# A change to a kernel

A Trainium2 kernel in Tile. Each change is traced through the code before it is run; then its result is given, and at the end why.

## The inputs

From the reference program:

~~~python
D_MODEL = 1024
BATCH = 1
SEQ = 512
DEPTH = 1
MEM_LEN = 256
EPS = 1e-6
MLA_HEADS = 8
Q_LORA = 384
KV_LORA = 256
D_NOPE = 64
D_ROPE = 32
D_QK = D_NOPE + D_ROPE
D_V = 64
MLA_WIDTH = MLA_HEADS * D_V
ROPE_THETA = 10000.0
Q_BLOCK = 128
SSM_GROUPS = 32
SSM_GROUP_CH = 16
SSM_WIDTH = SSM_GROUPS * SSM_GROUP_CH
SSM_STATE = 64
DT_MIN = 1e-3
DT_MAX = 1e-1
X_HEADS = 4
X_HEAD_DIM = 128
X_WIDTH = X_HEADS * X_HEAD_DIM
N_BRANCH = 3
D_FF = 2816
CONV_WIDTH = 3
IN_WIDTH = Q_LORA + KV_LORA + D_ROPE + SSM_WIDTH + X_WIDTH + N_BRANCH * D_MODEL
kernel_name = "hybrid_mla_s5_memxattn_convffn"
~~~

The reference program's inputs, by name, type and shape:

~~~text
x: float32 [1, 512, 1024]
mem: float32 [1, 256, 1024]
positions: int32 [1, 512]
norm_mix_g: float32 [1, 1024]
w_in: float32 [1, 1024, 4768]
q_a_norm_g: float32 [1, 384]
w_q_b: float32 [1, 384, 768]
kv_a_norm_g: float32 [1, 256]
w_kv_b: float32 [1, 256, 1024]
q_norm_g: float32 [1, 96]
k_norm_g: float32 [1, 96]
w_o_mla: float32 [1, 512, 1024]
ssm_lambda_re: float32 [1, 32, 64]
ssm_lambda_im: float32 [1, 32, 64]
ssm_log_dt: float32 [1, 32]
ssm_b_re: float32 [1, 32, 64, 16]
ssm_b_im: float32 [1, 32, 64, 16]
ssm_c_re: float32 [1, 32, 16, 64]
ssm_c_im: float32 [1, 32, 16, 64]
ssm_d: float32 [1, 32, 16]
w_glu: float32 [1, 512, 512]
b_glu: float32 [1, 512]
w_o_ssm: float32 [1, 512, 1024]
mem_norm_g: float32 [1, 1024]
w_mem_kv: float32 [1, 1024, 1024]
xq_norm_g: float32 [1, 128]
xk_norm_g: float32 [1, 128]
w_o_cross: float32 [1, 512, 1024]
b_gate: float32 [1, 3072]
w_out: float32 [1, 1024, 1024]
norm_ffn_g: float32 [1, 1024]
w_up: float32 [1, 1024, 5632]
conv_w: float32 [1, 3, 5632]
conv_b: float32 [1, 5632]
w_down: float32 [1, 2816, 1024]
~~~

## The kernel

This version passes the check below. Parts that the changes do not touch are left out, as marked.

~~~python
from contextlib import ExitStack
import numpy as np
import concourse.bass as bass
import concourse.tile as tile
from concourse import mybir
from concourse._compat import with_exitstack
from concourse.masks import make_identity
F32 = mybir.dt.float32
F32R = mybir.dt.float32r
I32 = mybir.dt.int32
AF = mybir.ActivationFunctionType
ALU = mybir.AluOpType
AX = mybir.AxisListType
D, L, MEM = 1024, 512, 256
KC = D // 128
NT = L // 128
QL, KVL, NOPE, ROPE, DQK, DV, HEADS = 384, 256, 64, 32, 96, 64, 8
SW, XW, XH, XD = 512, 512, 4, 128
DFF = 2816
NFF = DFF // 128
GP = 16
EPS = 1e-6
NK2 = 63
THETA = 10000.0
PV = {}
# ... lines 26 to 31 left out
NPV = _o
def _split_bits(v, bits):
    m, e = np.frexp(v)
    return float(np.ldexp(np.floor(m * 2.0 ** bits) / 2.0 ** bits, e))
TWO_PI = 2.0 * np.pi
P1 = _split_bits(TWO_PI, 12)
P2 = _split_bits(TWO_PI - P1, 12)
P3 = float(np.float32(TWO_PI - P1 - P2))
MAGIC = 12582912.0
PI_LO = 3.1415925
@with_exitstack
def hybrid_layer_kernel(ctx, tc, xT, memT, pos, pv, grow, lam, sbc, dcol, wu, wa, wkr, wqb, wkvb, wglu, wxq, wmem,
                        wg, woa, wob, woc, wout, wup, wdn, outT, dbg=None):
    nc = tc.nc
    V, S, P, T = nc.vector, nc.scalar, nc.gpsimd, nc.tensor
    cp = ctx.enter_context(tc.tile_pool(name="const", bufs=1))
    k8p = ctx.enter_context(tc.tile_pool(name="k8", bufs=4))
    k2p = ctx.enter_context(tc.tile_pool(name="k2", bufs=NK2))
    smp = ctx.enter_context(tc.tile_pool(name="sml", bufs=24))
    wrp = ctx.enter_context(tc.tile_pool(name="wr", bufs=3))
    wsp = ctx.enter_context(tc.tile_pool(name="ws", bufs=3))
    psp = ctx.enter_context(tc.tile_pool(name="ps", bufs=1, space=bass.MemoryType.PSUM))
    cnt = [0]
    def nm(b):
        cnt[0] += 1
        return f"{b}_{cnt[0]}"
    def k8(shape, dt=F32, b="k8"):
        return k8p.tile(shape, dt, tag="k8", name=nm(b))
    def k2(shape, dt=F32, b="k2"):
        return k2p.tile(shape, dt, tag="k2", name=nm(b))
    def sml(shape, b="sm"):
        return smp.tile(shape, F32, tag="sml", name=nm(b))
    def cst(shape, dt=F32, b="c"):
        n = nm(b)
        return cp.tile(shape, dt, tag=n, name=n)
    PSB = {"mm": 3, "sc": 2, "tr": 2, "sm": 1}
    def ps(tag, shape=None):
        return psp.tile(shape or [128, 512], F32, tag=tag, name=nm("ps" + tag), bufs=PSB[tag])
    def tt(out, a, b, op, eng=None):
        (eng or V).tensor_tensor(out, a, b, op=op)
    def mul(out, a, b, eng=None):
        tt(out, a, b, ALU.mult, eng)
    def add(out, a, b, eng=None):
        tt(out, a, b, ALU.add, eng)
    def sub(out, a, b, eng=None):
        tt(out, a, b, ALU.subtract, eng)
    def ts(out, a, s1, s2, o0, o1, eng=None):
        (eng or V).tensor_scalar(out, a, s1, s2, op0=o0, op1=o1)
    def split(hi, lo, src, scale=None):
        if scale is None:
            S.activation(hi, src, AF.Copy)
            sub(lo, src, hi.bitcast(F32))
        else:
            S.activation(hi, src, AF.Copy, scale=scale)
            V.scalar_tensor_tensor(lo, src, scale, hi.bitcast(F32), op0=ALU.mult, op1=ALU.subtract)
    def rsqrt(out, in_, n):
        P.tensor_tensor(out, in_, mhalf[:, :n], op=ALU.pow)
    def bc(ap, shape):
        return ap.to_broadcast(shape)
    def wunit(src, cols):
        r = wrp.tile([128, 1024], F32, tag="wr", name=nm("wr"))
        nc.sync.dma_start(r[:, :cols], src)
        s = wsp.tile([128, 2, 1024], F32R, tag="ws", name=nm("ws"))
        split(s[:, 0, :cols], s[:, 1, :cols], r[:, :cols])
        return s
    def mm3(out, lh, ll, rh, rl, start, stop):
        T.matmul(out, lh, rh, start=start, stop=False)
        T.matmul(out, lh, rl, start=False, stop=False)
        T.matmul(out, ll, rh, start=False, stop=stop)
    pvt = cst([128, NPV], b="pv")
    nc.gpsimd.dma_start(pvt, pv)
    def pc(name, i=0):
        return pvt[:, PV[name] + i:PV[name] + i + 1]
    ones = cst([128, 1], b="ones")
    V.memset(ones, 1.0)
    mhalf = cst([128, 32], b="mhalf")
    V.memset(mhalf, -0.5)
    idt = cst([128, 128], b="idt")
    make_identity(nc, idt)
    idr = cst([128, 128], F32R, b="idr")
    V.tensor_copy(idr, idt)
    mtmp = k2([128, 128], b="mtmp")
    P.memset(mtmp, 0.0)
    P.affine_select(out=mtmp, in_=mtmp, compare_op=ALU.is_ge, fill=-1e30, base=0, pattern=[[-1, 128]],
                    channel_multiplier=1)
    maskr = cst([128, 128], F32R, b="maskr")
    V.tensor_copy(maskr, mtmp)
    xs = [[k2([128, L], F32R, b="xs") for _ in range(KC)] for _ in range(2)]
    acc = k2([128, L], b="accx")
    ups = [ps("mm"), ps("mm"), ps("mm"), ps("sc")]
    us = []
    for kc in range(KC):
        xc = k2([128, L], b="xc")
        nc.sync.dma_start(xc, xT[:, kc])
        if kc % 2 == 0:
            us.append(wunit(wu[:, kc:kc + 2].rearrange("p k n -> p (k n)"), 1024))
        split(xs[0][kc], xs[1][kc], xc, scale=pc("norm_mix_g", kc))
        if kc == 0:
            S.activation(acc, xc, AF.Square)
        else:
            sq = k2([128, L], b="sqx")
            S.activation(sq, xc, AF.Square)
            add(acc, acc, sq, P)
        u = us[kc // 2]
        w = slice((kc % 2) * 512, (kc % 2) * 512 + 512)
        for s in range(4):
            mm3(ups[s], xs[0][kc][:, s::4], xs[1][kc][:, s::4], u[:, 0, w], u[:, 1, w], kc == 0, kc == KC - 1)
    pm = ps("sm")
    for t in range(4):
        T.matmul(pm[:, t:t + 1], acc[:, t * 128:(t + 1) * 128], ones, start=True, stop=True)
        T.matmul(pm[:, 4 + t:5 + t], acc[:, t::4], ones, start=True, stop=True)
    mx = cst([128, 8], b="mx")
    ts(mx, pm[:, :8], 1.0 / D, EPS, ALU.mult, ALU.add)
    rx = cst([128, 8], b="rx")
    rsqrt(rx, mx, 8)
    ex = cst([128, 4], b="ex")
    ts(ex, mx[:, :4], EPS, None, ALU.mult, ALU.bypass)
    def bcast_rows(dst, r):
        pb = ps("mm")
        for t in range(4):
            T.matmul(pb[:, t * 128:(t + 1) * 128], bc(r[:, t:t + 1], [128, 128]), idt, start=True, stop=True)
        V.tensor_copy(dst, pb)
    rB = cp.tile([128, L], F32, tag="rB", name="rB")
    bcast_rows(rB, rx)
    UA = [k2([128, 4, 4, 32], b="UA") for _ in range(4)]
    for s in range(4):
        for g in range(4):
            S.activation(UA[g][:, :, s], ups[s][:, g * 128:(g + 1) * 128].rearrange("p (g c) -> p g c", c=32), AF.Copy,
                         scale=rx[:, 4 + s:5 + s])
    def reduce_angle(a, k, kh):
        ts(k, a, 1.0 / TWO_PI, MAGIC, ALU.mult, ALU.add)
        ts(k, k, -MAGIC, None, ALU.add, ALU.bypass)
        ts(kh, k, 1.0 / 4096.0, MAGIC, ALU.mult, ALU.add)
        ts(kh, kh, -MAGIC, 4096.0, ALU.add, ALU.mult)
        sub(k, k, kh)
        for p in (P1, P2, P3):
            V.scalar_tensor_tensor(a, kh, -p, a, op0=ALU.mult, op1=ALU.add)
            V.scalar_tensor_tensor(a, k, -p, a, op0=ALU.mult, op1=ALU.add)
        ts(k, a, 1.0 / TWO_PI, MAGIC, ALU.mult, ALU.add)
        ts(k, k, -MAGIC, None, ALU.add, ALU.bypass)
        V.scalar_tensor_tensor(a, k, -(P1 + P2), a, op0=ALU.mult, op1=ALU.add)
        V.scalar_tensor_tensor(a, k, -P3, a, op0=ALU.mult, op1=ALU.add)
        ts(a, a, PI_LO, -PI_LO, ALU.min, ALU.max)
    def cmul(dr, di, xr, xi, ar, ai, t1, t2, eng):
        mul(t1, xr, ar, eng)
        mul(t2, xi, ai, eng)
        sub(dr, t1, t2, eng)
        mul(t1, xr, ai, eng)
        mul(t2, xi, ar, eng)
        add(di, t1, t2, eng)
    ss = {}
    def ssm_params():
        lm = cst([128, 3, GP], b="lam")
        nc.gpsimd.dma_start(lm, lam)
        dc = cst([32, GP], b="dcol")
        nc.gpsimd.dma_start(dc, dcol)
        lr, li = lm[:, 0], lm[:, 1]
        w = [cst([128, GP], b="sw") for _ in range(15)]
        dt, mag, th, k, kh, sn, cs, ar, ai, er, den, fr, fi, t1, m4 = w
        S.activation(dt, lm[:, 2], AF.Exp)
        mul(mag, lr, dt)
        S.activation(mag, mag, AF.Exp)
        mul(th, li, dt)
        reduce_angle(th, k, kh)
        S.activation(sn, th, AF.Sin)
        S.activation(cs, th, AF.Sin, scale=0.5)
        mul(cs, cs, cs)
        ts(cs, cs, -2.0, 1.0, ALU.mult, ALU.add)
        mul(ar, mag, cs)
        mul(ai, mag, sn)
        ts(er, ar, -1.0, None, ALU.add, ALU.bypass)
        mul(den, lr, lr)
        mul(t1, li, li)
        add(den, den, t1)
        V.reciprocal(den, den)
        mul(fr, er, lr)
        mul(t1, ai, li)
        add(fr, fr, t1)
        mul(fr, fr, den)
        mul(fi, ai, lr)
        mul(t1, er, li)
        sub(fi, fi, t1)
        mul(fi, fi, den)
        mul(m4, mag, mag)
        mul(m4, m4, m4)
        pw = []
        c, sv = cs, sn
        for i in range(8):
            c2, s2 = cst([128, GP], b="pwc"), cst([128, GP], b="pws")
            mul(t1, sv, sv)
            mul(c2, c, c)
            sub(c2, c2, t1)
            mul(t1, c, sv)
            ts(s2, t1, 2.0, None, ALU.mult, ALU.bypass)
            c, sv = c2, s2
            if i >= 1:
                pw.append((c, sv))
        ss.update(ar=ar, ai=ai, fr=fr, fi=fi, m4=m4, dc=dc, pw=pw)
    def gen_ssm():
        ar, ai, fr, fi, m4, dc, pw = (ss[k] for k in ("ar", "ai", "fr", "fi", "m4", "dc", "pw"))
        yTs = k8([128, 4, L], b="yT")
        ysp = [k8([128, 4, L], F32R, b="ysp") for _ in range(2)]
        ss["y"], ss["ysp"] = yTs, [[t[:, g] for g in range(4)] for t in ysp]
        for g in range(4):
            gs = slice(4 * g, 4 * g + 4)
            def b3(x, n=32):
                return bc(x[:, gs].unsqueeze(2), [128, 4, n])
            U = k2([128, 4, 128], b="U")
            pt = ps("tr", [128, 4, 128])
            for i in range(4):
                T.transpose(pt[:, i], UA[g][:, i].rearrange("p s c -> p (s c)"), idt)
            S.copy(U, pt)
            bt = k2([128, 4, 4, 32], b="bt")
            nc.gpsimd.dma_start(bt, sbc[g])
            tmp = k2([128, 4, 4, 32], b="stmp")
            t1, t2 = tmp[:, 0], tmp[:, 1]
            sh = [128, 4, 4, 32]
            Bp = [k2(sh, b="Bp") for _ in range(2)]
            br, bi, cr, ci = bt[:, 0], bt[:, 1], bt[:, 2], bt[:, 3]
            cmul(Bp[0][:, :, 3], Bp[1][:, :, 3], br, bi, b3(fr), b3(fi), t1, t2, P)
            yield
            for s in (2, 1, 0):
                cmul(Bp[0][:, :, s], Bp[1][:, :, s], Bp[0][:, :, s + 1], Bp[1][:, :, s + 1], b3(ar), b3(ai), t1, t2, P)
            yield
            BT = [k2([128, 4, 128], b="BT") for _ in range(2)]
            for r in range(2):
                pt = ps("tr", [128, 4, 128])
                for i in range(4):
                    T.transpose(pt[:, i], Bp[r][:, i].rearrange("p s c -> p (s c)"), idt)
                S.copy(BT[r], pt)
            G = [k2(sh, b="G") for _ in range(2)]
            cn = tmp[:, 2]
            ts(cn, ci, -1.0, None, ALU.mult, ALU.bypass, P)
            pr, pn = cr, cn
            for t in range(4):
                gr, gn = G[0][:, :, t], G[1][:, :, t]
                mul(t1, pr, b3(ar), P)
                mul(t2, pn, b3(ai), P)
                add(gr, t1, t2, P)
                mul(t1, pn, b3(ar), P)
                mul(t2, pr, b3(ai), P)
                sub(gn, t1, t2, P)
                pr, pn = gr, gn
            yield
            Ks = k2([32, 4, 4, 32], b="Ks")
            pk = ps("tr", [128, 4, 128])
            for i in range(4):
                for r, c0 in ((0, cr), (1, cn)):
                    T.matmul(pk[:32, i, 0:32], Bp[r][:, i, 3], c0[:, i], start=r == 0, stop=r == 1)
                for r in range(2):
                    T.matmul(pk[:32, i, 32:128], Bp[r][:, i, 3], G[r][:, i, 0:3].rearrange("p t c -> p (t c)"),
                             start=r == 0, stop=r == 1)
            S.copy(Ks.rearrange("p g t c -> p g (t c)"), pk[:32])
            dd = tmp[:32, 3]
            mul(dd, bc(idt[:32, None, :32], [32, 4, 32]), bc(dc[:, gs].unsqueeze(2), [32, 4, 32]), P)
            add(Ks[:, :, 0], Ks[:, :, 0], dd, P)
            M = k2(sh, b="M")
            P.memset(M, 0.0)
            for s in range(4):
                V.tensor_copy(M[32 * s:32 * s + 32, :, s:4], Ks[:, :, 0:4 - s])
            yield
            E = [k2([128, 4, 128], b="E") for _ in range(2)]
            te = k2([128, 2, 256], b="te")
            V.memset(E[0][:, :, 0:1], 1.0)
            V.memset(E[1][:, :, 0:1], 0.0)
            for lv in range(7):
                n = 1 << lv
                q = [te[:, i, :4 * n].rearrange("p (g n) -> p g n", n=n) for i in range(2)]
                c, sv = pw[lv]
                cmul(E[0][:, :, n:2 * n], E[1][:, :, n:2 * n], E[0][:, :, 0:n], E[1][:, :, 0:n], b3(c, n), b3(sv, n),
                     q[0], q[1], V)
            yield
            z = [ps("sc", [128, 4, 128]) for _ in range(2)]
            for r in range(2):
                for i in range(4):
                    T.matmul(z[r][:, i], BT[r][:, i], U[:, i], start=True, stop=True)
            zs = [128, 4, 128]
            Er, Ei = E
            a, b, wr, wi = [k2(zs, b="z") for _ in range(4)]
            mul(a, z[0], Er)
            mul(b, z[1], Ei)
            add(wr, a, b)
            mul(a, z[1], Er)
            mul(b, z[0], Ei)
            sub(wi, a, b)
            Y = [a, b]
            for r, w in ((0, wr), (1, wi)):
                for i in range(4):
                    V.tensor_tensor_scan(Y[r][:, i], bc(m4[:, 4 * g + i:4 * g + i + 1], [128, 128]), w[:, i], 0.0,
                                         op0=ALU.mult, op1=ALU.add)
            yield
            X = [k2(zs, b="X") for _ in range(2)]
            t1, t2 = wr, wi
            n = slice(0, 127)
            mul(t1[:, :, n], Y[0][:, :, n], Er[:, :, n])
            mul(t2[:, :, n], Y[1][:, :, n], Ei[:, :, n])
            V.memset(X[0][:, :, 0:1], 0.0)
            sub(X[0][:, :, 1:128], t1[:, :, n], t2[:, :, n])
            mul(t1[:, :, n], Y[0][:, :, n], Ei[:, :, n])
            mul(t2[:, :, n], Y[1][:, :, n], Er[:, :, n])
            V.memset(X[1][:, :, 0:1], 0.0)
            add(X[1][:, :, 1:128], t1[:, :, n], t2[:, :, n])
            yield
            py = ps("sc", [128, 4, 128])
            for i in range(4):
                T.matmul(py[:, i], U[:, i], M[:, i].rearrange("p t c -> p (t c)"), start=True, stop=False)
                T.matmul(py[:, i], X[0][:, i], G[0][:, i].rearrange("p t c -> p (t c)"), start=False, stop=False)
                T.matmul(py[:, i], X[1][:, i], G[1][:, i].rearrange("p t c -> p (t c)"), start=False, stop=True)
            yg = k2([128, 4, 4, 32], b="yg")
            S.activation(yg.rearrange("p t g c -> p g t c"), py.rearrange("p g (t c) -> p g t c", c=32),
                         AF.Gelu_apprx_tanh)
            pt = ps("tr")
            for t in range(4):
                T.transpose(pt[:, t * 128:(t + 1) * 128], yg[:, t].rearrange("p g c -> p (g c)"), idt)
            S.copy(yTs[:, g], pt)
            split(ysp[0][:, g], ysp[1][:, g], yTs[:, g])
            yield
    def dense(w, c0, kn, rhs, out):
        for k in range(kn):
            sl = slice(c0 + k * 128, c0 + k * 128 + 128)
            mm3(out, w[:, 0, sl], w[:, 1, sl], rhs[0][k], rhs[1][k], k == 0, k == kn - 1)
    SB = {}
    def gen_glu():
        o = [[k2([128, L], F32R, b="ssmo") for _ in range(4)] for _ in range(2)]
        SB["ssm"] = o
        for m2 in range(2):
            u = wunit(wglu[m2], 1024)
            for i in range(2):
                m = 2 * m2 + i
                p = ps("mm")
                dense(u, i * 512, 4, ss["ysp"], p)
                sg = k2([128, L], b="sg")
                S.activation(sg, p, AF.Sigmoid, bias=pc("b_glu", m))
                mul(sg, sg, ss["y"][:, m], P)
                split(o[0][m], o[1][m], sg)
            yield
    merged = {}
    def mg(m):
        if m not in merged:
            merged[m] = k2([128, L], b="merged")
        return merged[m]
    def gen_gate(i, sink):
        for m in range(KC):
            p = ps("mm")
            dense(wunit(wg[i * KC + m], 1024), 0, KC, xs, p)
            t = k2([128, L], b="gt")
            mul(t, p, rB)
            o = sink(m)
            S.activation(o, t, AF.Sigmoid, bias=pc("b_gate", i * KC + m))
            yield
    def gen_branch(i, key, w, perm=False, gated=False):
        br = SB[key]
        for m2 in range(4):
            g = {}
            if not gated:
                for j in range(2):
                    m = 2 * m2 + j
                    p = ps("mm")
                    dense(wunit(wg[i * KC + m], 1024), 0, KC, xs, p)
                    t = k2([128, L], b="gt")
                    mul(t, p, rB)
                    S.activation(t, t, AF.Sigmoid, bias=pc("b_gate", i * KC + m))
                    g[m] = t
                    yield
            u = wunit(w[m2], 1024)
            for j in range(2):
                m = 2 * m2 + j
                p = ps("mm")
                dense(u, j * 512, 4, br, p)
                if perm:
                    src = p.rearrange("p (t j) -> p j t", t=4)
                    vw = lambda a: a.rearrange("p (j t) -> p j t", t=4)
                else:
                    src, vw = p, lambda a: a
                if gated:
                    mul(vw(mg(m)), src, vw(mg(m)))
                else:
                    mul(vw(g[m]), src, vw(g[m]))
                    add(mg(m), mg(m), g[m], P)
            yield
    ml = {}
    def gen_stage_a():
        cq = [[k2([128, L], F32R, b="cq") for _ in range(3)] for _ in range(2)]
        ckv = [[k2([128, L], F32R, b="ckv") for _ in range(2)] for _ in range(2)]
        pm = ps("sm")
        sqs = []
        for m in range(5):
            p = ps("mm")
            dense(wunit(wa[m], 1024), 0, KC, xs, p)
            sq = k2([128, L], b="sq")
            S.activation(sq, p, AF.Square)
            if m < 3:
                split(cq[0][m], cq[1][m], p, scale=pc("q_a_g", m))
            else:
                split(ckv[0][m - 3], ckv[1][m - 3], p, scale=pc("kv_a_g", m - 3))
            for t in range(4):
                T.matmul(pm[:, m * 4 + t:m * 4 + t + 1], sq[:, t * 128:(t + 1) * 128], ones, start=True, stop=True)
            yield
        ssq, mcq, mckv, e2, e3 = [cst([128, 4], b="st") for _ in range(5)]
        V.tensor_reduce(ssq, pm[:, 0:12].rearrange("p (m t) -> p t m", t=4), axis=AX.X, op=ALU.add)
        V.scalar_tensor_tensor(mcq, ssq, 1.0 / QL, ex, op0=ALU.mult, op1=ALU.add)
        ts(e2, mcq, EPS * DQK, None, ALU.mult, ALU.bypass)
        V.tensor_reduce(ssq, pm[:, 12:20].rearrange("p (m t) -> p t m", t=4), axis=AX.X, op=ALU.add)
        V.scalar_tensor_tensor(mckv, ssq, 1.0 / KVL, ex, op0=ALU.mult, op1=ALU.add)
        pi = k2([128, L], I32, b="pi")
        nc.gpsimd.dma_start(pi, pos)
        ang, ka, kb = k2([128, L], b="ang"), k2([128, L], b="ka"), k2([128, L], b="kb")
        V.tensor_copy(ang, pi)
        ts(ang, ang, pc("inv_freq"), None, ALU.mult, ALU.bypass)
        reduce_angle(ang, ka, kb)
        tq = k2([128, L], b="tq")
        V.memset(tq[0:64], 1.0)
        S.activation(ka[64:96], ang[64:96], AF.Sin, scale=0.5)
        mul(ka[64:96], ka[64:96], ka[64:96])
        ts(tq[64:96], ka[64:96], -2.0, 1.0, ALU.mult, ALU.add)
        S.activation(tq[96:128], ang[96:128], AF.Sin)
        ts(tq[96:128], tq[96:128], pc("sign")[96:128], None, ALU.mult, ALU.bypass)
        pt = ps("tr", [128, 4, 128])
        for t in range(4):
            T.transpose(pt[:, t], tq[:, t * 128:(t + 1) * 128], idt)
        ttok = k2([128, 4, 64], b="ttok")
        S.copy(ttok, pt[:, :, 64:128])
        gq = cst([128, 1], b="gq")
        mul(gq, pc("q_g"), pc("k_nope_g"))
        ts(tq, tq, gq, None, ALU.mult, ALU.bypass)
        yield
        p = ps("mm")
        u = wunit(wkr, 256)
# ... lines 460 to 462 left out
        kr = k2([32, L], b="kr")
        S.copy(kr, p[:32])
        pt = ps("tr", [128, 4, 128])
        for t in range(4):
            T.transpose(pt[:, t, 0:32], kr[:, t * 128:(t + 1) * 128], idt[:32, :32])
        krt = k2([128, 4, 32], b="krt")
        V.tensor_copy(krt, pt[:, :, 0:32])
        sqk = k2([128, 4, 32], b="sqk")
        mul(sqk, krt, krt)
        skr = cst([128, 4], b="skr")
        V.tensor_reduce(skr, sqk, axis=AX.X, op=ALU.add)
        gr = cst([128, 64], b="grow")
        nc.gpsimd.dma_start(gr, grow)
        ke = k2([128, 4, 64], b="ke")
        for o, i in ((0, 0), (32, 16), (48, 0)):
            n = 32 if o == 0 else 16
            mul(ke[:, :, o:o + n], krt[:, :, i:i + n], bc(gr[:, None, o:o + n], [128, 4, n]))
        mul(ke, ke, ttok)
        Rk = cst([128, 4, 32], b="Rk")
        add(Rk, ke[:, :, 0:32], ke[:, :, 32:64])
        rat, ak, svk, qr = [cst([128, 4], b="st") for _ in range(4)]
        V.reciprocal(rat, mx[:, 0:4])
        mul(rat, rat, mckv)
        mul(ak, rat, skr)
        ts(ak, ak, 1.0 / DQK, None, ALU.mult, ALU.bypass)
        V.scalar_tensor_tensor(ak, mckv, EPS, ak, op0=ALU.mult, op1=ALU.add)
# ... lines 489 to 493 left out
    V.memset(phalf, 0.5)
    def softmax(sc, n, scale, width):
        nmx = sml([128, n], b="nmx")
        V.tensor_reduce(nmx, sc, axis=AX.X, op=ALU.max, negate=True)
# ... lines 498 to 500 left out
        sm = sml([128, n], b="sum")
# ... lines 502 to 509 left out
    def gen_mla():
        at = [[k2([128, L], F32R, b="at") for _ in range(4)] for _ in range(2)]
        SB["mla"] = at
        cq, ckv, tq = ml["cq"], ml["ckv"], ml["tq"]
        for hp in range(4):
# ... lines 515 to 540 left out
            pm = ps("sm")
# ... lines 542 to 558 left out
                pt = ps("tr")
# ... lines 560 to 568 left out
            for hh in range(2):
                qh, ql, kh, kl = qk[hh]
                PT = [k8([128, 13, 128], F32R, b="PT") for _ in range(2)]
# ... lines 572 to 578 left out
                    pt = ps("tr")
# ... lines 580 to 592 left out
    xa = {}
    def gen_mem():
        pm = ps("sm")
        am = k2([128, MEM], b="am")
# ... lines 597 to 647 left out
            pt = ps("tr", [128, 2, MEM])
# ... lines 649 to 656 left out
    def gen_cross():
        gx = cst([128, 1], b="gx")
        mul(gx, pc("xq_g"), pc("xk_g"))
        ex128 = cst([128, 4], b="ex128")
        ts(ex128, ex, float(XD), None, ALU.mult, ALU.bypass)
        o = [[k2([128, L], F32R, b="xo") for _ in range(XH)] for _ in range(2)]
        SB["cross"] = o
        kT, vx = xa["kT"], xa["vx"]
        for h in range(XH):
            p = ps("mm")
            dense(wunit(wxq[h], 1024), 0, KC, xs, p)
            sq = k2([128, L], b="sqx")
            S.activation(sq, p, AF.Square)
            pm = ps("sm")
            for t in range(4):
                T.matmul(pm[:, t:t + 1], sq[:, t * 128:(t + 1) * 128], ones, start=True, stop=True)
            q = [k2([128, L], F32R, b="xq") for _ in range(2)]
            split(q[0], q[1], p, scale=gx)
            mq, sc = sml([128, 4], b="mqx"), sml([128, 4], b="scx")
            add(mq, pm[:, 0:4], ex128)
            rsqrt(sc, mq, 4)
            yield
            PT = [k8([128, 2, L], F32R, b="PTx") for _ in range(2)]
            kh, kl = kT[h // 2][0][:, h % 2], kT[h // 2][1][:, h % 2]
            for q2 in range(2):
                pscore = ps("sc", [128, 2, MEM])
                for i in range(2):
                    qs = slice((2 * q2 + i) * 128, (2 * q2 + i + 1) * 128)
                    mm3(pscore[:, i], q[0][:, qs], q[1][:, qs], kh, kl, True, True)
                e = softmax(pscore, 2, sc[:, 2 * q2:2 * q2 + 2], MEM)
                pt = ps("tr", [128, 2, 256])
                for mt_ in range(2):
                    for i in range(2):
                        T.transpose(pt[:, mt_, i * 128:(i + 1) * 128], e[:, i, mt_ * 128:(mt_ + 1) * 128], idt)
                split(PT[0][:, :, q2 * 256:(q2 + 1) * 256], PT[1][:, :, q2 * 256:(q2 + 1) * 256], pt)
            yield
            po = ps("mm")
            for mt_ in range(2):
                vs = slice(h * 128, (h + 1) * 128)
                mm3(po, vx[0][mt_][:, vs], vx[1][mt_][:, vs], PT[0][:, mt_], PT[1][:, mt_], mt_ == 0, mt_ == 1)
            split(o[0][h], o[1][h], po)
            yield
    def w_out_ffn():
# ... lines 700 to 704 left out
        for m in range(KC):
# ... lines 706 to 716 left out
            else:
                sq = k2([128, L], b="sq2")
                S.activation(sq, xm, AF.Square)
                add(acc2, acc2, sq, P)
        pm = ps("sm")
        for t in range(4):
            T.matmul(pm[:, t:t + 1], acc2[:, t * 128:(t + 1) * 128], ones, start=True, stop=True)
        m2, r2 = cst([128, 4], b="st"), cst([128, 4], b="st")
        ts(m2, pm[:, 0:4], 1.0 / D, EPS, ALU.mult, ALU.add)
        rsqrt(r2, m2, 4)
        r2B = cp.tile([128, L], F32, tag="rB", name="r2B")
        bcast_rows(r2B, r2)
        act = [[], []]
        big = [k8([128, 4, L], F32R, b="act") for _ in range(4)]
        for j in range(NFF):
            for r in range(2):
                act[r].append(big[2 * r + j // 4][:, j % 4] if j < 8 else k2([128, L], F32R, b="act"))
            y = []
            for half in range(2):
                b = half * NFF + j
                p = ps("mm")
                dense(wunit(wup[2 * j + half], 1024), 0, KC, hs, p)
                z = k2([128, L], b="z")
                mul(z, p, r2B)
                c = k2([128, L], b="cv")
                S.activation(c, z, AF.Identity, bias=pc("conv_b", b), scale=pc("conv_w", 2 * 44 + b))
                V.scalar_tensor_tensor(c[:, 1:], z[:, :L - 1], pc("conv_w", 44 + b), c[:, 1:], op0=ALU.mult,
                                       op1=ALU.add)
                V.scalar_tensor_tensor(c[:, 2:], z[:, :L - 2], pc("conv_w", b), c[:, 2:], op0=ALU.mult,
                                       op1=ALU.add)
                y.append(c)
            S.activation(y[0], y[0], AF.Silu)
            mul(y[0], y[0], y[1], P)
            split(act[0][j], act[1][j], y[0])
        for m in range(KC):
            p = ps("mm")
# ... lines 753 to 756 left out
                    mm3(p, u[:, 0, sl], u[:, 1, sl], act[0][k], act[1][k], k == 0, k == NFF - 1)
            o = k2([128, L], b="o")
            add(o, p, x1[m])
            nc.sync.dma_start(outT[m], o)
    def adv(g, n=1):
        for _ in range(n):
            if next(g, "end") == "end":
                return False
        return True
    def run(g):
        while adv(g):
            pass
    ssm_params()
    sg = gen_ssm()
    sa = gen_stage_a()
    while adv(sa):
        adv(sg, 2)
    g1 = gen_gate(1, mg)
    while adv(g1):
        adv(sg, 2)
    run(sg)
    run(gen_glu())
    run(gen_branch(1, "ssm", wob, perm=True, gated=True))
    run(gen_mem())
    run(gen_cross())
    ma, fl = gen_mla(), gen_branch(2, "cross", woc)
    while adv(ma):
        adv(fl)
    run(fl)
    run(gen_branch(0, "mla", woa))
    w_out_ffn()
def _pack(w):
    k, m = w.shape
    return np.ascontiguousarray(
        w.reshape(k // 128, 128, m // 128, 128).transpose(2, 1, 0, 3).reshape(m // 128, 128, k))
def _pairs(p):
    n, q, k = p.shape
    return np.ascontiguousarray(p.reshape(n // 2, 2, q, k).transpose(0, 2, 1, 3).reshape(n // 2, q, 2 * k))
def _rows(w):
    k, n = w.shape
    return np.ascontiguousarray(w.reshape(k // 128, 128, n).transpose(1, 0, 2))
def _cols(v):
    return np.asarray(v).reshape(-1, 128).T
def _layout(inp):
    a = {k: np.asarray(v) for k, v in inp.items()}
# ... lines 802 to 804 left out
    o = {}
    o["xT"] = _rows(np.ascontiguousarray(w["x"].T))
    o["memT"] = _rows(np.ascontiguousarray(w["mem"].T))
    o["pos"] = np.ascontiguousarray(np.broadcast_to(w["positions"][None, :], (128, L)))
    swp = np.concatenate([np.arange(16, 32), np.arange(0, 16)])
    qg, kg = w["q_norm_g"], w["k_norm_g"]
    inv = (THETA ** (-np.arange(0, ROPE, 2, dtype=np.float64) / ROPE)).astype(f)
    freq = np.concatenate([np.zeros(64, f), inv, inv, inv, inv])
    sign = np.concatenate([np.ones(96, f), -np.ones(16, f), np.ones(16, f)])
    cols = [_cols(w["norm_mix_g"]), _cols(w["q_a_norm_g"]), _cols(w["kv_a_norm_g"]), _cols(w["mem_norm_g"]),
            _cols(w["b_gate"]), _cols(w["b_glu"]), _cols(w["norm_ffn_g"]), _cols(w["conv_w"].reshape(-1)),
            _cols(w["conv_b"]), _cols(w["xq_norm_g"]), _cols(w["xk_norm_g"]),
            _cols(np.concatenate([qg, qg[64:][swp]])), _cols(np.concatenate([kg[:64], np.ones(64, f)])),
            freq[:, None], sign[:, None]]
    o["pv"] = np.ascontiguousarray(np.concatenate(cols, 1))
    o["grow"] = np.ascontiguousarray(np.broadcast_to(np.concatenate([kg[64:], kg[64:][swp]])[None], (128, 64)))
    def gpn(v):
        return v.reshape(GP, 2 * 64).T
    ldt = np.repeat(w["ssm_log_dt"], 64)
    o["lam"] = np.ascontiguousarray(
        np.stack([gpn(w["ssm_lambda_re"]), gpn(w["ssm_lambda_im"]), gpn(ldt)], 1))
    sbc = np.zeros((2, 64, 4, GP, 2, 16), f)
    for i, n in enumerate(("ssm_b_re", "ssm_b_im", "ssm_c_re", "ssm_c_im")):
        v = w[n]
        if i >= 2:
            v = v.transpose(0, 2, 1)
        v = v.reshape(GP, 2, 64, 16)
        for g in range(2):
            sbc[g, :, i, :, g, :] = v[:, g].transpose(1, 0, 2)
    o["sbc"] = np.ascontiguousarray(sbc.reshape(128, 4, 4, 4, 32).transpose(2, 0, 1, 3, 4))
    o["dcol"] = np.ascontiguousarray(w["ssm_d"].reshape(GP, 32).T)
    o["wu"] = _rows(win[:, 672:1184])
    o["wa"] = _pack(win[:, :640])
    o["wkr"] = np.ascontiguousarray(_rows(win[:, 640:672]).reshape(128, 256))
    wq = w["w_q_b"].reshape(QL, HEADS, DQK)
    wq = np.concatenate([wq, wq[:, :, 64:][:, :, swp]], 2).reshape(QL, HEADS * 128)
    o["wqb"] = _pairs(_pack(wq))
    wk = w["w_kv_b"].reshape(KVL, 4, 2, 2, 64).transpose(0, 1, 3, 2, 4).reshape(2, 128, 4, 256)
    o["wkvb"] = np.ascontiguousarray(wk.transpose(2, 1, 0, 3).reshape(4, 128, 512))
    o["wglu"] = _pairs(_pack(w["w_glu"]))
    o["wxq"] = _pack(win[:, 1184:1696])
    o["wmem"] = np.ascontiguousarray(
        w["w_mem_kv"].reshape(4, 2, 128, 2, 512).transpose(3, 0, 2, 1, 4).reshape(8, 128, 1024))
    o["wg"] = _pack(win[:, 1696:])
    o["woa"] = _pairs(_pack(w["w_o_mla"]))
    o["wob"] = _pairs(_pack(w["w_o_ssm"]))
    o["woc"] = _pairs(_pack(w["w_o_cross"]))
    o["wout"] = _pack(w["w_out"])
    up = _pack(w["w_up"])
    o["wup"] = np.ascontiguousarray(np.stack([up[:NFF], up[NFF:]], 1).reshape(2 * NFF, 128, 1024))
    o["wdn"] = _pack(w["w_down"])
    return o
def kernel(**inputs):
    import concourse.bacc as _bacc
    from concourse.bass_utils import run_bass_kernel_spmd as _run
    arrays = {f"in_{k}_dram": v for k, v in _layout(inputs).items()}
    nc = _bacc.Bacc("TRN2", target_bir_lowering=False, num_devices=1)
    args = [nc.dram_tensor(k, v.shape, mybir.dt.from_np(v.dtype), kind="ExternalInput").ap()
            for k, v in arrays.items()]
    args.append(nc.dram_tensor("out_0_dram", (KC, 128, L), F32, kind="ExternalOutput").ap())
    with tile.TileContext(nc) as tc:
        hybrid_layer_kernel(tc, *args)
    r = _run(nc, [arrays], core_ids=[0])
    got = r.results[0]["out_0_dram"]
    return np.ascontiguousarray(got.reshape(D, L).T).reshape(1, L, D)
~~~

## The check

Each version is built for the chip and then run in the instruction-level simulator with its race detector on. The run must end, and the outputs must be finite and agree with the reference within bounds. A version can fail by a data race, a semaphore race, a deadlock, NaN or inf, wrong values, a read of memory that it has not written, or a refusal by the build. The simulator fills memory that was never written with NaN and refuses most reads of bytes that still belong to an earlier tile. Tile gives a tile its slot at its first write; tiles of one tag take their slots in the order in which the code first writes them, while other ready work may be reordered; a deadlock over slots is found when the kernel is built.

## Change 1, to the kernel above

~~~diff
--- before.py
+++ after.py
@@ -61,6 +61,8 @@
         return k2p.tile(shape, dt, tag="k2", name=nm(b))
     def sml(shape, b="sm"):
         return smp.tile(shape, F32, tag="sml", name=nm(b))
+    def sml32(shape, b):
+        return smp.tile(shape, F32, tag="s32", name=nm(b), bufs=2)
     def cst(shape, dt=F32, b="c"):
         n = nm(b)
         return cp.tile(shape, dt, tag=n, name=n)
@@ -153,11 +155,9 @@
         V.tensor_copy(dst, pb)
     rB = cp.tile([128, L], F32, tag="rB", name="rB")
     bcast_rows(rB, rx)
-    UA = [k2([128, 4, 4, 32], b="UA") for _ in range(4)]
+    UA = k8([128, GP, 4, 32], b="UA")
     for s in range(4):
-        for g in range(4):
-            S.activation(UA[g][:, :, s], ups[s][:, g * 128:(g + 1) * 128].rearrange("p (g c) -> p g c", c=32), AF.Copy,
-                         scale=rx[:, 4 + s:5 + s])
+        S.activation(UA[:, :, s], ups[s].rearrange("p (g c) -> p g c", c=32), AF.Copy, scale=rx[:, 4 + s:5 + s])
     def reduce_angle(a, k, kh):
         ts(k, a, 1.0 / TWO_PI, MAGIC, ALU.mult, ALU.add)
         ts(k, k, -MAGIC, None, ALU.add, ALU.bypass)
@@ -229,60 +229,71 @@
         ss.update(ar=ar, ai=ai, fr=fr, fi=fi, m4=m4, dc=dc, pw=pw)
     def gen_ssm():
         ar, ai, fr, fi, m4, dc, pw = (ss[k] for k in ("ar", "ai", "fr", "fi", "m4", "dc", "pw"))
+        bt = k8([128, 8, GP, 16], b="bt")
+        nc.gpsimd.dma_start(bt[:, 0:4], sbc)
+        Bp, G = k8([128, 2, GP, 4, 16], b="Bp"), k8([128, 2, GP, 4, 16], b="G")
+        br, bi, cr, ci = (bt[:, i] for i in range(4))
+        t1, t2, cn = bt[:, 4], bt[:, 5], bt[:, 6]
+        def b16(x):
+            return bc(x.unsqueeze(2), [128, GP, 16])
+        cmul(Bp[:, 0, :, 3], Bp[:, 1, :, 3], br, bi, b16(fr), b16(fi), t1, t2, V)
+        for s in (2, 1, 0):
+            cmul(Bp[:, 0, :, s], Bp[:, 1, :, s], Bp[:, 0, :, s + 1], Bp[:, 1, :, s + 1], b16(ar), b16(ai), t1, t2, V)
+        yield
+        ts(cn, ci, -1.0, None, ALU.mult, ALU.bypass, P)
+        t1, t2 = ci, bt[:, 7]
+        pr, pn = cr, cn
+        for t in range(4):
+            gr, gn = G[:, 0, :, t], G[:, 1, :, t]
+            mul(t1, pr, b16(ar), P)
+            mul(t2, pn, b16(ai), P)
+            add(gr, t1, t2, P)
+            mul(t1, pn, b16(ar), P)
+            mul(t2, pr, b16(ai), P)
+            sub(gn, t1, t2, P)
+            pr, pn = gr, gn
+        yield
+        U = []
+        for g in range(4):
+            pt = ps("tr", [128, 4, 128])
+            for i in range(4):
+                T.transpose(pt[:, i], UA[:, 4 * g + i].rearrange("p s c -> p (s c)"), idt)
+            U.append(k2([128, 4, 128], b="U"))
+            S.copy(U[g], pt)
+        yield
+        def pad(src, n):
+            d = k2([128, 4 * n, 2, 16], b="pad")
+            P.memset(d, 0.0)
+            for h in range(2):
+                S.copy(d[64 * h:64 * h + 64, :, h], src[64 * h:64 * h + 64])
+            return d.rearrange("p (g n) h c -> p g n (h c)", n=n)
         yTs = k8([128, 4, L], b="yT")
-        ysp = [k8([128, 4, L], F32R, b="ysp") for _ in range(2)]
-        ss["y"], ss["ysp"] = yTs, [[t[:, g] for g in range(4)] for t in ysp]
+        ss["y"] = yTs
         for g in range(4):
             gs = slice(4 * g, 4 * g + 4)
-            def b3(x, n=32):
+            def b3(x, n):
                 return bc(x[:, gs].unsqueeze(2), [128, 4, n])
-            U = k2([128, 4, 128], b="U")
-            pt = ps("tr", [128, 4, 128])
-            for i in range(4):
-                T.transpose(pt[:, i], UA[g][:, i].rearrange("p s c -> p (s c)"), idt)
-            S.copy(U, pt)
-            bt = k2([128, 4, 4, 32], b="bt")
-            nc.gpsimd.dma_start(bt, sbc[g])
-            tmp = k2([128, 4, 4, 32], b="stmp")
-            t1, t2 = tmp[:, 0], tmp[:, 1]
             sh = [128, 4, 4, 32]
-            Bp = [k2(sh, b="Bp") for _ in range(2)]
-            br, bi, cr, ci = bt[:, 0], bt[:, 1], bt[:, 2], bt[:, 3]
-            cmul(Bp[0][:, :, 3], Bp[1][:, :, 3], br, bi, b3(fr), b3(fi), t1, t2, P)
-            yield
-            for s in (2, 1, 0):
-                cmul(Bp[0][:, :, s], Bp[1][:, :, s], Bp[0][:, :, s + 1], Bp[1][:, :, s + 1], b3(ar), b3(ai), t1, t2, P)
-            yield
+            Bd = [pad(Bp[:, r, gs].rearrange("p g s c -> p (g s) c"), 4) for r in range(2)]
+            Gd = [pad(G[:, r, gs].rearrange("p g s c -> p (g s) c"), 4) for r in range(2)]
+            Cd = [pad(x[:, gs], 1) for x in (cr, cn)]
             BT = [k2([128, 4, 128], b="BT") for _ in range(2)]
             for r in range(2):
                 pt = ps("tr", [128, 4, 128])
                 for i in range(4):
-                    T.transpose(pt[:, i], Bp[r][:, i].rearrange("p s c -> p (s c)"), idt)
+                    T.transpose(pt[:, i], Bd[r][:, i].rearrange("p s c -> p (s c)"), idt)
                 S.copy(BT[r], pt)
-            G = [k2(sh, b="G") for _ in range(2)]
-            cn = tmp[:, 2]
-            ts(cn, ci, -1.0, None, ALU.mult, ALU.bypass, P)
-            pr, pn = cr, cn
-            for t in range(4):
-                gr, gn = G[0][:, :, t], G[1][:, :, t]
-                mul(t1, pr, b3(ar), P)
-                mul(t2, pn, b3(ai), P)
-                add(gr, t1, t2, P)
-                mul(t1, pn, b3(ar), P)
-                mul(t2, pr, b3(ai), P)
-                sub(gn, t1, t2, P)
-                pr, pn = gr, gn
             yield
             Ks = k2([32, 4, 4, 32], b="Ks")
             pk = ps("tr", [128, 4, 128])
             for i in range(4):
-                for r, c0 in ((0, cr), (1, cn)):
-                    T.matmul(pk[:32, i, 0:32], Bp[r][:, i, 3], c0[:, i], start=r == 0, stop=r == 1)
                 for r in range(2):
-                    T.matmul(pk[:32, i, 32:128], Bp[r][:, i, 3], G[r][:, i, 0:3].rearrange("p t c -> p (t c)"),
+                    T.matmul(pk[:32, i, 0:32], Bd[r][:, i, 3], Cd[r][:, i, 0], start=r == 0, stop=r == 1)
+                for r in range(2):
+                    T.matmul(pk[:32, i, 32:128], Bd[r][:, i, 3], Gd[r][:, i, 0:3].rearrange("p t c -> p (t c)"),
                              start=r == 0, stop=r == 1)
             S.copy(Ks.rearrange("p g t c -> p g (t c)"), pk[:32])
-            dd = tmp[:32, 3]
+            dd = sml32([32, 4, 32], b="dd")
             mul(dd, bc(idt[:32, None, :32], [32, 4, 32]), bc(dc[:, gs].unsqueeze(2), [32, 4, 32]), P)
             add(Ks[:, :, 0], Ks[:, :, 0], dd, P)
             M = k2(sh, b="M")
@@ -292,19 +303,19 @@
             yield
             E = [k2([128, 4, 128], b="E") for _ in range(2)]
             te = k2([128, 2, 256], b="te")
-            V.memset(E[0][:, :, 0:1], 1.0)
-            V.memset(E[1][:, :, 0:1], 0.0)
+            P.memset(E[0][:, :, 0:1], 1.0)
+            P.memset(E[1][:, :, 0:1], 0.0)
             for lv in range(7):
                 n = 1 << lv
                 q = [te[:, i, :4 * n].rearrange("p (g n) -> p g n", n=n) for i in range(2)]
                 c, sv = pw[lv]
                 cmul(E[0][:, :, n:2 * n], E[1][:, :, n:2 * n], E[0][:, :, 0:n], E[1][:, :, 0:n], b3(c, n), b3(sv, n),
-                     q[0], q[1], V)
+                     q[0], q[1], P)
             yield
             z = [ps("sc", [128, 4, 128]) for _ in range(2)]
             for r in range(2):
                 for i in range(4):
-                    T.matmul(z[r][:, i], BT[r][:, i], U[:, i], start=True, stop=True)
+                    T.matmul(z[r][:, i], BT[r][:, i], U[g][:, i], start=True, stop=True)
             zs = [128, 4, 128]
             Er, Ei = E
             a, b, wr, wi = [k2(zs, b="z") for _ in range(4)]
@@ -334,9 +345,9 @@
             yield
             py = ps("sc", [128, 4, 128])
             for i in range(4):
-                T.matmul(py[:, i], U[:, i], M[:, i].rearrange("p t c -> p (t c)"), start=True, stop=False)
-                T.matmul(py[:, i], X[0][:, i], G[0][:, i].rearrange("p t c -> p (t c)"), start=False, stop=False)
-                T.matmul(py[:, i], X[1][:, i], G[1][:, i].rearrange("p t c -> p (t c)"), start=False, stop=True)
+                T.matmul(py[:, i], U[g][:, i], M[:, i].rearrange("p t c -> p (t c)"), start=True, stop=False)
+                T.matmul(py[:, i], X[0][:, i], Gd[0][:, i].rearrange("p t c -> p (t c)"), start=False, stop=False)
+                T.matmul(py[:, i], X[1][:, i], Gd[1][:, i].rearrange("p t c -> p (t c)"), start=False, stop=True)
             yg = k2([128, 4, 4, 32], b="yg")
             S.activation(yg.rearrange("p t g c -> p g t c"), py.rearrange("p g (t c) -> p g t c", c=32),
                          AF.Gelu_apprx_tanh)
@@ -344,7 +355,6 @@
             for t in range(4):
                 T.transpose(pt[:, t * 128:(t + 1) * 128], yg[:, t].rearrange("p g c -> p (g c)"), idt)
             S.copy(yTs[:, g], pt)
-            split(ysp[0][:, g], ysp[1][:, g], yTs[:, g])
             yield
     def dense(w, c0, kn, rhs, out):
         for k in range(kn):
@@ -352,6 +362,9 @@
             mm3(out, w[:, 0, sl], w[:, 1, sl], rhs[0][k], rhs[1][k], k == 0, k == kn - 1)
     SB = {}
     def gen_glu():
+        ysp = [[k2([128, L], F32R, b="ysp") for _ in range(4)] for _ in range(2)]
+        for g in range(4):
+            split(ysp[0][g], ysp[1][g], ss["y"][:, g])
         o = [[k2([128, L], F32R, b="ssmo") for _ in range(4)] for _ in range(2)]
         SB["ssm"] = o
         for m2 in range(2):
@@ -359,7 +372,7 @@
             for i in range(2):
                 m = 2 * m2 + i
                 p = ps("mm")
-                dense(u, i * 512, 4, ss["ysp"], p)
+                dense(u, i * 512, 4, ysp, p)
                 sg = k2([128, L], b="sg")
                 S.activation(sg, p, AF.Sigmoid, bias=pc("b_glu", m))
                 mul(sg, sg, ss["y"][:, m], P)
@@ -766,21 +779,18 @@
     def run(g):
         while adv(g):
             pass
+    def chain(*gs):
+        for g in gs:
+            yield from g
+    def weave(*pairs):
+        live = list(pairs)
+        while live:
+            live = [(g, n) for g, n in live if adv(g, n)]
     ssm_params()
-    sg = gen_ssm()
-    sa = gen_stage_a()
-    while adv(sa):
-        adv(sg, 2)
-    g1 = gen_gate(1, mg)
-    while adv(g1):
-        adv(sg, 2)
-    run(sg)
-    run(gen_glu())
-    run(gen_branch(1, "ssm", wob, perm=True, gated=True))
-    run(gen_mem())
-    run(gen_cross())
+    weave((gen_ssm(), 1), (chain(gen_gate(1, mg), gen_mem()), 1))
+    weave((gen_cross(), 1), (chain(gen_glu(), gen_branch(1, "ssm", wob, perm=True, gated=True), gen_stage_a()), 1))
     ma, fl = gen_mla(), gen_branch(2, "cross", woc)
-    while adv(ma):
+    while adv(ma, 2):
         adv(fl)
     run(fl)
     run(gen_branch(0, "mla", woa))
@@ -823,15 +833,11 @@
     ldt = np.repeat(w["ssm_log_dt"], 64)
     o["lam"] = np.ascontiguousarray(
         np.stack([gpn(w["ssm_lambda_re"]), gpn(w["ssm_lambda_im"]), gpn(ldt)], 1))
-    sbc = np.zeros((2, 64, 4, GP, 2, 16), f)
-    for i, n in enumerate(("ssm_b_re", "ssm_b_im", "ssm_c_re", "ssm_c_im")):
-        v = w[n]
-        if i >= 2:
-            v = v.transpose(0, 2, 1)
-        v = v.reshape(GP, 2, 64, 16)
-        for g in range(2):
-            sbc[g, :, i, :, g, :] = v[:, g].transpose(1, 0, 2)
-    o["sbc"] = np.ascontiguousarray(sbc.reshape(128, 4, 4, 4, 32).transpose(2, 0, 1, 3, 4))
+    sbc = []
+    for n in ("ssm_b_re", "ssm_b_im", "ssm_c_re", "ssm_c_im"):
+        v = w[n] if "_b_" in n else w[n].transpose(0, 2, 1)
+        sbc.append(v.reshape(GP, 128, 16).transpose(1, 0, 2))
+    o["sbc"] = np.ascontiguousarray(np.stack(sbc, 1))
     o["dcol"] = np.ascontiguousarray(w["ssm_d"].reshape(GP, 32).T)
     o["wu"] = _rows(win[:, 672:1184])
     o["wa"] = _pack(win[:, :640])
~~~

### Trace

**Step 1. Hunks, in order.**
1. `sml32`: new tag `s32` in `smp`, 2 bufs.
2. `UA`: four k2 tiles become one k8 tile [128,16,4,32].
3. `gen_ssm` head: `bt`, `Bp`, `G` become k8 tiles over all 16 group pairs; B and C recurrences are hoisted; `U` is a list of four; `pad` builds block-diagonal k2 tiles; `ysp` leaves k8.
4. `dd` uses `sml32`; the `E` work moves from V to P.
5. z and y matmuls use `U[g]`, `Gd`.
6. `ysp` split moves into `gen_glu`, 8 k2 tiles.
7. Driver: `chain` and `weave`; new interleavings, including `gen_cross` with glu, branch 1 and `gen_stage_a`; `adv(ma, 2)`.
8. `_layout`: `sbc` is compact, [128,4,16,16].

**Step 2. Space.** Is there room? `s32` adds 2 x 4 x 32 x 4 = 1024 bytes. k2 is 63 x 2048 = 129024, k8 4 x 8192 = 32768, wr 12288, ws 24576: 198656 together. The printed constants come to roughly 8 KiB (pv is 239 columns, 956 bytes; rB 2048; idt, idr, maskr and Rk 2048; 15 `sw` and 16 power tiles 1984; the rest small). That gives near 207 to 208 thousand against about 212992. Some constants and the largest `sml` shape are on left-out lines, so the sum cannot be completed; nothing printed exceeds the limit.

**Step 3. Shapes of the k8 tiles.** `UA`, `bt`, `Bp` and `G` each hold 2048 floats, 8192 bytes, exactly one k8 slot, so four slots fill. `yTs` is the fifth. Its first write is `S.copy(yTs[:, g], pt)` at g=0, after `UA`'s last read in the U transposes, so `UA`'s slot serves it. Whether `gen_mem` takes k8 tiles is on left-out lines.

**Step 4. Recurrence data.** Does `t1, t2 = ci, bt[:, 7]` destroy something still needed? `ci` is read last by `ts(cn, ci, -1.0, ...)`, on the same engine just before; later readers take `cr` and `cn`, which are `bt[:, 2]` and `bt[:, 6]`. Slices 4 to 7 are each written before being read. V and P use different slices of `bt`; the hazards against its load are Tile's to order.

**Step 5. `pad`.** `Bp[:, r, gs]` is [128,4,4,16] and merges to 16 x 16. `P.memset(d, 0.0)` covers all of d, then two 64-partition ACT copies fill `d[64h.., :, h]`. The host's `v.reshape(GP, 128, 16)` puts group 2g+h at partitions 64h, the old `sbc[g, :, i, :, g, :]` placement. `Cd[r][:, i, 0]` is [128,32]. Values agree with the former block-diagonal tiles.

**Step 6. Engines.** `E`, `te` and `pw` are SBUF, so P may hold them. `dd` starts at partition 0 as do `idt[:32]` and `dc`. No GpSimd operand is in PSUM.

**Step 7. Names read lazily.** Generators run at their first `next`: `gen_cross` reads `xa["kT"]` after the first weave; `gen_branch` reads `SB["ssm"]` after `gen_glu` within the chain; `gen_mla` reads `ml` after stage a. `ss["ysp"]` has no remaining printed reader. These hold.

**Step 8. First weave, PSUM.** `gen_ssm` uses `tr` and `sc` and never `sm`; `gen_gate` uses `mm`. `gen_mem` uses `sm` with no partner taking that tag. The k2 count for `gen_ssm` peaks near 16 beside 16 xs and 8 merged; `gen_mem`'s own demand is unseen, so this is left open.

**Step 9. Second weave, tag `sm`.** `PSB` gives `"sm": 1`. Stage a does `pm = ps("sm")` before its m loop, writes `pm[:, m * 4 + t:...]` in five sections with a `yield` after each, and reads it only afterwards by `V.tensor_reduce(ssq, pm[:, 0:12]...)` and `pm[:, 12:20]`. So it holds the only slot over five yields. `gen_cross` takes `pm = ps("sm")` once per head. Do they meet?

Yields of the chain: `gen_glu` gives 2 (m2 = 0, 1), rounds 1 and 2. The gated branch skips its inner yield and gives 4, rounds 3 to 6. Stage a sections m=0..4 fall in rounds 7, 8, 9, 10, 11, and the reduces in round 12. `gen_cross` yields three times a head, so its `sm` use falls in rounds 1, 4, 7, 10, and cross goes first in every round.

Round 1 and 4: cross writes and reads its `pm` by `add(mq, pm[:, 0:4], ex128)` before the yield, while the chain uses no `sm`. Round 7: head 2 finishes with `pm`, then stage a takes the slot. Round 10: head 3 writes a new `pm` while stage a still has m=3, m=4 and the reduces to come.

**Step 10. Can reordering rescue head 3?** Its `pm` matmul must wait for the release after round 12's reduce. Stage a's m=3 and m=4 could go ahead if their own slots allow. Round 11 begins with cross: `e = softmax(pscore, 2, sc[...], MEM)`, and `sc` comes from `rsqrt(sc, mq, 4)`, hence from the blocked `pm`. `e` is [128,2,256] floats, one 2 KiB slot; its pool is on left-out lines of `softmax`, though 2 KiB is the k2 size. Stage a's m=4 in the same round, later in code, first writes `sq = k2(...)` and `ckv[..][1]`, also k2. Tiles of one tag are first written in code order, so if `e` is a k2 tile, m=4's `sq` waits for `e`, `e` for head 3's `pm`, that for the reduce, and the reduce for m=4's columns of `pm`. That closes a cycle over slots.

Formerly stage a was woven with `gen_ssm`, which has no `sm`, and `gen_cross` ran alone, so the conflict is new.

**Step 11. MLA loop.** `adv(ma, 2)` only shifts the interleaving; `gen_mla` has its own `sm`, and `gen_branch` uses `mm` alone. No further `sm` overlap is printed there.

**Step 12. Weighing.** The data rewrite in `gen_ssm` traces as equal. The one-slot `sm` tile held by stage a across rounds 7 to 12, met by head 3's `sm` tile at round 10, is the leading fault. Its cycle leans on `e` sharing the k2 tag, which its size makes likely. The build should be expected to report a deadlock over slots, before any value is compared.

Verdict before the run: it deadlocks (chance of passing: 7 in 100).

### Result

The version deadlocked.

~~~text
DeadlockException: Deadlock detected!
Tile pssm_472_2447 (needed by I-2448, InstMatmult from kernel.py::685) is waiting for a slot of tag 'sm' of pool 'ps' (bufs=1); all of that tag's slots are held by pssm_438_2237.
Tile ws_573_2853 (needed by I-2854, InstActivation from kernel.py::84) is waiting for a slot of tag 'ws' of pool 'ws' (bufs=3); all of that tag's slots are held by ws_517_2652, ws_539_2722, ws_551_2776.
Tile wr_647_3154 (needed by I-3155, InstDMACopy from kernel.py::95) is waiting for a slot of tag 'wr' of pool 'wr' (bufs=3); all of that tag's slots are held by wr_572_2851, wr_609_2988, wr_643_3119.
If the tiles on a line above must be live at the same time, raise bufs= for their tag or give some of them another tag.
  line 871, in kernel: with tile.TileContext(nc) as tc:
~~~

## Trying a fix

Steps 9 and 10 found this fault: `pssm_438_2237` is stage a's `pm`, held over five yields, and `pssm_472_2447` is head 3's `pm`. The `ws` and `wr` lines are later weight units queued behind it. The repair tried here frees the slot within each section.

~~~diff
--- before.py
+++ after.py
@@ -427,6 +427,5 @@
         cq = [[k2([128, L], F32R, b="cq") for _ in range(3)] for _ in range(2)]
         ckv = [[k2([128, L], F32R, b="ckv") for _ in range(2)] for _ in range(2)]
-        pm = ps("sm")
-        sqs = []
+        sums = cst([128, 20], b="sums")
         for m in range(5):
             p = ps("mm")
@@ -438,12 +437,14 @@
             else:
                 split(ckv[0][m - 3], ckv[1][m - 3], p, scale=pc("kv_a_g", m - 3))
+            pm = ps("sm")
             for t in range(4):
-                T.matmul(pm[:, m * 4 + t:m * 4 + t + 1], sq[:, t * 128:(t + 1) * 128], ones, start=True, stop=True)
+                T.matmul(pm[:, t:t + 1], sq[:, t * 128:(t + 1) * 128], ones, start=True, stop=True)
+            V.tensor_copy(sums[:, m * 4:m * 4 + 4], pm[:, 0:4])
             yield
         ssq, mcq, mckv, e2, e3 = [cst([128, 4], b="st") for _ in range(5)]
-        V.tensor_reduce(ssq, pm[:, 0:12].rearrange("p (m t) -> p t m", t=4), axis=AX.X, op=ALU.add)
+        V.tensor_reduce(ssq, sums[:, 0:12].rearrange("p (m t) -> p t m", t=4), axis=AX.X, op=ALU.add)
         V.scalar_tensor_tensor(mcq, ssq, 1.0 / QL, ex, op0=ALU.mult, op1=ALU.add)
         ts(e2, mcq, EPS * DQK, None, ALU.mult, ALU.bypass)
-        V.tensor_reduce(ssq, pm[:, 12:20].rearrange("p (m t) -> p t m", t=4), axis=AX.X, op=ALU.add)
+        V.tensor_reduce(ssq, sums[:, 12:20].rearrange("p (m t) -> p t m", t=4), axis=AX.X, op=ALU.add)
         V.scalar_tensor_tensor(mckv, ssq, 1.0 / KVL, ex, op0=ALU.mult, op1=ALU.add)
         pi = k2([128, L], I32, b="pi")
~~~

Each stage a section now takes `sm`, copies four columns to `sums` and is done with the slot before its yield, so head 3 no longer waits on later code. The twenty sums keep their order. `sums` costs 80 bytes before padding, against a total that step 2 could not complete. The `k2` count in the second weave comes to about 60 of 63 with likely shares for `gen_mem`, so a hidden second fault remains possible. Chance of passing: 80 in 100.

The patched version passed the check.

The run confirms that emptying `pm` before each `yield` ends the deadlock, and that `k2` and the space suffice; it was not run on a chip. The patch cures the fault for the check and keeps the weave. It adds five small copies on V and the tile `sums`. Line 685 in the message is the matmul into `pm` in `gen_cross`: line 672 before the change, moved down 13 lines by the diff. The holder is stage a's `pm`, the only `sm` tile of that weave that stays live across a `yield`, and head 3 is the only head that takes its `pm` after it, so the waiting tile is head 3's.

## Why change 1 failed

The rule, as the check states it, is that a tile takes its slot at its first write and that tiles of one tag are first written in code order; `PSB` gives `sm` one slot. The work that a tile of that tag still needs must therefore not wait behind the next tile of that tag. Before the change stage a was woven with `gen_ssm`, which takes no `sm`, and `gen_cross` ran alone.

On a chip. The build stops while the instructions are being ordered, so no program exists and nothing reaches a chip.

The trace in hindsight. Steps 9 and 10 decided it: the message confirms the tag, its single slot, the holder and the waiting matmul. The recounted 198656 bytes, 239 columns and rounds 1, 4, 7, 10 against 7 to 11 hold. Step 10 rested on a guess about `e`'s pool; the message names no `k2` tile, so that edge stays likely, not shown. Steps 2, 3 and 8 left doubts on unprinted lines. The patched version keeps the `gen_ssm` rewrite and the weave and passes, so the doubts about space and `gen_mem`'s slots closed without a failure.

To carry over. When generators are woven in a new order, list every tile that stays live across a `yield`, and check whether such tiles can hold all the slots of a tag that the new partner takes, be it one slot or several, and whether the holders' remaining work waits behind the partner's blocked work, for example on another shared tag.
